# A change to a kernel

A Trainium2 kernel in raw Bass. Each change is traced through the code before it is run; then its result is given, and at the end why.

## The inputs

From the reference program:

~~~python
D_MODEL = 1024
BATCH = 1
SEQ = 256
DEPTH = 1
HEAD_DIM = 64
RWKV_HEADS = 6
RWKV_W = RWKV_HEADS * HEAD_DIM
D_DECAY_LORA = 64
D_AAA_LORA = 64
D_GATE_LORA = 128
RWKV_SPLITS = (RWKV_W, RWKV_W, RWKV_W, D_DECAY_LORA, D_AAA_LORA, D_GATE_LORA)
RWKV_COLS = sum(RWKV_SPLITS)
GN_EPS = 64e-5
NSA_Q_HEADS = 6
NSA_KV_GROUPS = 2
NSA_Q_PER_KV = NSA_Q_HEADS // NSA_KV_GROUPS
NSA_W = NSA_Q_HEADS * HEAD_DIM
NSA_KV_W = NSA_KV_GROUPS * HEAD_DIM
NSA_N_BRANCH = 3
NSA_SPLITS = (NSA_W,) + (NSA_KV_W,) * 6 + (NSA_Q_HEADS * NSA_N_BRANCH,)
NSA_COLS = sum(NSA_SPLITS)
CMP_LEN = 32
CMP_STRIDE = 16
CMP_HIDDEN = 128
SEL_LEN = 64
SEL_TOPK = 16
WINDOW = 512
Q_BLOCK = 64
FORCED_BONUS = 1e3
NEG_INF = -1e30
S5_GROUPS = 16
S5_CH = 16
S5_W = S5_GROUPS * S5_CH
S5_STATE = 64
DT_MIN = 0.001
DT_MAX = 0.1
D_MIX = RWKV_W + NSA_W + S5_W
N_IN = RWKV_COLS + NSA_COLS + S5_W
D_FF = 2816
CONV_W = 3
PLE_DIM = 256
NORM_EPS = 1e-6
DEPTH_2 = 2
N_POOL_LAYERS = DEPTH_2 // 2
ATTN_BLOCK = 128
def setup_inputs(seed=0):
    out = dict(first_inputs(seed))
    for name, value in second_inputs(seed + 1).items():
        if name != "x":
            out[name + "_2"] = value
    return out
def setup_inputs(seed=0):
    import zlib
    import numpy as np
    out = dict(_drawn_inputs(seed))
    spreads = {}
    factors = {'post_mix_norm': 3.738,
     'pre_ffn_norm': 3.498,
     'post_ffn_norm': 4.765,
     'rw_k_k': 7.73,
     'rw_k_a': 4.228,
     'rw_gn_w': 4.828,
     'rw_gn_b': 4.522,
     'cmp_pe_k': 64.0,
     'cmp_pe_v': 8.0,
     's5_lam_re': 64.0,
     's5_lam_im': 25.6,
     's5_log_dt': 26.544,
     's5_b_re': 36.896,
     's5_b_im': 35.752,
     's5_c_re': 36.808,
     's5_c_im': 36.28,
     'conv_b': 3.578,
     'ple_norm': 8.0,
     'ada_b_2': 3.27,
     'norm1_g_2': 7.089,
     'norm2_g_2': 4.892,
     'pool_scale_2': 3.654,
     'kv_norm_g_2': 8.0,
     'kv_ada_b_2': 8.0,
     'ffn_conv_b_2': 8.0}
    for name, (base, spread) in spreads.items():
        noise = np.random.default_rng([zlib.crc32(name.encode()), seed]).standard_normal(out[name].shape)
        drawn = base * np.exp(spread * noise) if base else spread * noise
        out[name] = __import__('jax').numpy.asarray(drawn.astype(out[name].dtype))
    for name, factor in factors.items():
        out[name] = (out[name] * factor).astype(out[name].dtype)
    return out
~~~

## The kernel

This version passes the check below. Parts that the changes do not touch are left out, as marked.

~~~python
import math
from contextlib import ExitStack
import concourse.bass as bass
from concourse import mybir
F32 = mybir.dt.float32
F32R = mybir.dt.float32r
ALU = mybir.AluOpType
ACT = mybir.ActivationFunctionType
AX = mybir.AxisListType
P = 128
T = 256
D = 1024
KT = D // P
FF = 2816
FT = FF // P
HD = 64
BANKS = 8
# ... lines 18 to 41 left out
class Ledger:
    def __init__(self, eng, own):
        self.eng, self.own, self.count, self.open = eng, own, {}, {}
    def emit(self, ins, signal=None, value=None):
        signal = signal or self.own
        ins.then_inc(signal, 1)
        self.count[signal.name] = value or self.count.get(signal.name, 0) + 1
        self.open[signal.name] = (signal, self.count[signal.name])
    def settle(self):
        for signal, value in self.open.values():
            self.eng.wait_ge(signal, value)
        self.open = {}
def two_block_kernel(nc, a, out):
    ctx = ExitStack()
    with ctx:
        sems = {}
        def sem(name):
            if name not in sems:
                sems[name] = ctx.enter_context(nc.semaphore(name))
            return sems[name]
# ... lines 62 to 85 left out
        par = sb("par", 6 * P + 8)
# ... lines 87 to 107 left out
        arena = place("arena", ARENA0, F32, 1, ARENA)[:, 0, :]
# ... lines 109 to 113 left out
        def parts(name, off, *dims):
            assert off + math.prod(dims) <= ARENA
            return place(name, ARENA0 + off, F32R, *dims)
        banks = ctx.enter_context(nc.psum_tensor("banks", [P, BANKS, 512], F32))
# ... lines 118 to 170 left out
        ring_hi = parts("ring_hi", HI0, HI_SLOTS, SLOT)
        act = at(0, FT, T)
        act_lo, act_hi = parts("act_lo", 0, FT, T), parts("act_hi", 13312, FT, T)
        early_hi = parts("early_hi", M0 + 6144, 2, SLOT)
        eT_lo = parts("eT_lo", 8192, KT, T)
        assert 13312 + FT * T <= HI0
        ct = at(5632, 2, 2, T)
# ... lines 178 to 187 left out
        hn2_lo, hn2_hi = parts("hn2_lo", 14400, KT, T), parts("hn2_hi", 16448, KT, T)
# ... lines 189 to 229 left out
        def col(name, i=0):
            return par[:, row0[name] + i:row0[name] + i + 1]
        def cols(name, n, i=0):
            return par[:, row0[name] + i:row0[name] + i + n]
# ... lines 234 to 248 left out
        for i, (c0, c1) in enumerate(((KC_COL, KC_COL + HD), (VC_COL, VC_COL + HD), (KS_COL, KS_COL + HD),
# ... lines 250 to 259 left out
        for f, nm in enumerate(("cmp_w1_k", "cmp_w1_v")):
            chunk_src["cmp", f] = [a[nm][0].rearrange("(k p) n -> p k n", p=P)]
# ... lines 262 to 264 left out
        for nm, w, n in (("out", w_out, 4), ("pin", a["pool_w_in_2"][0], 4), ("pout", a["pool_w_out_2"][0], 4),
                         ("pleg", a["w_ple_gate"][0], 4), ("kv", a["w_kv_2"], 24), ("dq", a["attn_w_q_2"][0], 12),
                         ("do", a["attn_w_o_2"][0], 4)):
            for i in range(n):
                chunk_src[nm, i] = k256(w, i)
                split.add((nm, i))
        ffn_up = [a["w_up"][0], a["ffn_w_up_2"][0], a["ffn_w_up_2"][1]]
        ffn_down = [a["w_down"][0], a["ffn_w_down_2"][0], a["ffn_w_down_2"][1]]
        for f in range(3):
            for i in range(11):
                for x, nm in enumerate(("ug", "uu")):
                    chunk_src[nm, f, i] = k256(ffn_up[f], 11 * x + i)
                    split.add((nm, f, i))
            for m in range(4):
                for i in range(3):
                    chunk_src["down", f, m, i] = k256(ffn_down[f], m, 8 * i, min(8 * i + 8, FT))
                    split.add(("down", f, m, i))
        chunk_no, split_no = {}, {}
        chunk_landed, chunk_used = {}, {}
        used_at = {}
        def chunk_flat(key):
            n = sum(src.shape[1] * src.shape[2] for src in chunk_src[key])
            s = chunk_no[key] % SLOTS
            if key in early:
                return ring[:, s, 0:n], ring_lo[:, s, 0:n], early_hi[:, early.index(key) % 2, 0:n]
            return (ring[:, s, 0:n], ring_lo[:, s, 0:n],
                    ring_hi[:, split_no[key] % HI_SLOTS, 0:n] if key in split_no else None)
        def chunk_view(key):
            flat = chunk_flat(key)[0]
            if len(chunk_src[key]) > 1:
                n = chunk_src[key][0].shape[2]
                whole = shaped(flat, KT, 256 // n, n)
                return [whole[:, :, i, :] for i in range(256 // n)]
            return [shaped(flat, *chunk_src[key][0].shape[1:])]
        job_no = {}
        psum_ready = sem("psum_ready")
# ... lines 301 to 308 stand in the diff
            while k < n:
                m = min(n - k, P - (r + k) % P)
                pieces.append((r + k, m, src[k:k + m, :]))
                k += m
        soon = [x for x in pieces if x[0] + x[1] <= 3 * P]
        later = [x for x in pieces if x not in soon]
        straddling = [x for x in later if x[0] < 3 * P]
        assert row0["conv_w"] <= 3 * P and not straddling
        soon_total, later_total = 16 * len(soon), 16 * len(later) + 16
        def proj_share(i):
            return (3, 3, 3, 3, 2, 2, 2, 0)[i % 8]
        conv_base = [0, 2 * FT, 3 * FT]
        landed = [sem(f"slot_landed{s}") for s in range(SLOTS)]
        setup_in, small_in = sem("setup_in"), sem("small_in")
        block = ctx.enter_context(nc.Block())
        INV = [("L2", 0, 1, None, 4), ("N2", 1, 0, None, 5), ("L4", 5, 4, None, 6), ("Y1", 4, 7, 7, 8),
               ("T8", 6, 8, 8, 0), ("T8t", 0, None, None, 1), ("Ya", 2, 0, None, 4), ("T16", 1, 4, 0, 5),
               ("T16t", 5, None, None, 6), ("Yb", 3, 5, None, 7), ("T32", 6, 7, 5, 9)]
        def tmat(i):
            return KEEP[3] if i == 9 else TM[i]
        @block.tensor
# ... lines 330 to 339 stand in the diff
                if key not in chunk_no:
                    slot = len(chunk_no) % SLOTS
                    chunk_no[key] = len(chunk_no)
                    landed_count[slot] += 16 * len(chunk_src[key])
                    chunk_landed[key] = (landed[slot], landed_count[slot])
                    if key in early:
                        pe.wait_ge(sem("early_lo"), early.index(key) + 1)
                    elif key in split:
                        split_no[key] = len(split_no)
                        pe.wait_ge(sem("lo_ready"), split_no[key] + 1)
                    else:
                        pe.wait_ge(*chunk_landed[key])
                used_at[key] = job_no[current[0]]
                chunk_used[key] = (psum_ready, used_at[key] + 1)
                if key in split or key in early:
                    k, n = KT if key in early else chunk_src[key][0].shape[1], 0
                    n = chunk_flat(key)[0].shape[1] // k
                    return [shaped(part, k, n) for part in chunk_flat(key)[1:]]
                return chunk_view(key)
            def copied(job):
                pe.wait_ge(*freed(job))
            def mm(o, l, r, start=True, stop=True, **k):
# ... lines 362 to 400 left out
            def first_tiles(rnd, jobs, x, ks=tuple(range(KT))):
                low, high = x
                todo = []
                for job, key, c0 in jobs:
                    b = opened(job)[:, 0:T]
                    todo.append((b, [v[:, :, c0:c0 + P] for v in chunk(key)]))
                for t, (b, (w_lo, w_hi)) in enumerate(todo):
                    for n, k in enumerate(ks):
# ... lines 409 to 412 left out
                for t, (b, (_, w_hi)) in enumerate(todo):
                    for n, k in enumerate(ks):
# ... lines 415 to 425 left out
            def projection(rnd, name, key, x, ms=None, ks=tuple(range(KT))):
                tiles = [((name, m), (key, m // 2), 128 * (m % 2)) for m in range(8)]
                first_tiles(rnd, tiles[:4], x, ks)
                for t in tiles[4:7]:
                    split_tile(*t, x)
                if ms is None:
                    split_tile(*tiles[7], x)
                    return
                b = opened(tiles[7][0])
# ... lines 435 to 438 left out
                w = chunk(tiles[7][1])
# ... lines 440 to 456 left out
            def ada(n=1):
                for _ in range(n):
                    if ada_left:
# ... lines 460 to 470 left out
                        ada_open.append(i)
# ... lines 472 to 479 left out
            turn(("par", 0), [stage[:, i, :] for i in range(3)])
# ... lines 481 to 485 left out
            turn(("par", 1), [stage[:, 3 + i, :] for i in range(3)] + [dt_wide[0:8, :]])
# ... lines 487 to 491 left out
            for x, nm in enumerate(("kc", "kd")):
                for i in range(4):
                    split_tile((nm, i), ("keys", 2 * x + i // 2), 128 * (i % 2), xz)
# ... lines 495 to 586 left out
            def compressed_values():
                for s in range(2):
                    pe.wait_ge(sem("cmp_probs"), s + 1)
                    turn(("ct", s), [csc[:, s, 3 * g:3 * g + 3, :].rearrange("p a b -> p (a b)") for g in range(2)])
                    copied(("ct", s))
# ... lines 592 to 659 left out
            for s in range(2):
                cut = slice(s * P, s * P + P)
                for x, src in enumerate((W[6], W[7], W[8], zs[:, 6:9, :])):
# ... lines 663 to 673 left out
                for k, (name, lw, rw, add, dst) in enumerate(INV):
                    for p in range(2):
# ... lines 676 to 678 left out
                        for c in range(3):
                            o = b[:, c * P:c * P + P]
                            if rw is None:
# ... lines 682 to 749 left out
                copied(("rt", s))
                for q in range(max(1, 4 * s), 4 * s + 4):
                    for c in range(3):
                        o = c * P + 32 * (q % 4)
                        last = mm(b[:, o:o + 32], ST[:, q - 1, c, :], W[9][:, c, 32 * q:32 * q + 32],
                                  start=False, stop=(q == 4 * s + 3), skip_group_check=True)
                close(last)
            for s in range(2):
                copied(("ol", s))
            for c in range(3):
                b = opened(("gm", c))
                close(mm(b[:, 0:T], head_mean[:, :], zs[:, c, :]))
            for c in range(3):
                pe.wait_ge(sem("gn_sq"), c + 1)
                b = opened(("gv", c))
                close(mm(b[:, 0:T], head_mean[:, :], zs[:, 3 + c, :]))
            ada(28)
            ada_columns()
            for i in range(2):
                copied(("glu", i))
            for c in range(3):
                copied(("oT", c))
# ... lines 772 to 778 stand in the diff
                for m in range(4):
                    outs = [opened(("down", f, 2 * m + i)) for i in range(2)]
                    if m == 3:
                        current_job = current[0]
                        b_ms = opened(("ms", ms[0]))
                        current[0] = current_job
                    for c in range(3):
                        if m == 3 and c:
                            mean_square_of(ms[0], b_ms, ms[1], (2 * c - 2, 2 * c - 1))
                        key = ("down", f, m, c)
                        w = chunk(key)
                        n = chunk_src[key][0].shape[1]
                        for i in range(2):
                            for k in range(n):
                                t = 8 * c + k
                                if m == 0 and i == 0:
                                    pe.wait_ge(sem("act_split"), FT * f + t + 1)
                                last = three_passes(outs[i][:, 0:T], [v[:, k, i * P:i * P + P] for v in w],
                                                    (act_lo[:, t, :], act_hi[:, t, :]), t == 0, t == FT - 1)
                            if c == 2:
                                close(last)
                        if c < 2:
# ... lines 801 to 803 left out
                            used_at[key] = job_no["down", f, 2 * m] - 0.5
# ... lines 805 to 908 left out
        def taker(eng):
            def take(job):
                eng.wait_ge(psum_ready, job_no[job] + 1)
                return bank_of(job)
# ... lines 913 to 917 left out
        def small_inputs(eng):
# ... lines 919 to 925 left out
            for ri, nm in enumerate(("s5_b_re", "s5_b_im")):
                eng.dma_start(bfull[:, ri], a[nm][0].rearrange("(j g) n c -> (g n) j c", g=2)).then_inc(small_in, 16)
            for ri, nm in enumerate(("s5_c_re", "s5_c_im")):
                for x in range(2):
                    eng.dma_start(cdup[:, ri, :, HD * x:HD * x + HD],
                                   a[nm][0].rearrange("(f g) c n -> (g c) f n", f=2)).then_inc(small_in, 16)
        @block.sync
        def _(sp):
# ... lines 934 to 939 left out
            for n, key in enumerate(order):
# ... lines 941 to 953 left out
        def _(pool):
# ... lines 955 to 1000 left out
            for hh, sl in enumerate(nsa_slopes(6)):
# ... lines 1002 to 1039 left out
            for j in range(8):
# ... lines 1041 to 1044 left out
                if j >= 2:
                    pool.wait_ge(psum_ready, job_no["y5", j - 2] + 1)
# ... lines 1047 to 1066 left out
        def _(dve):
            led = Ledger(dve, sem("dve_own"))
            v = nc.vector
            take0 = taker(dve)
            ada_jobs = sorted((n, job) for job, n in job_no.items() if job[0] == "adc")
            def modulation_before(job):
                while ada_jobs and ada_jobs[0][0] < job_no[job]:
# ... lines 1074 to 1077 left out
            def take(job):
                modulation_before(job)
                return take0(job)
            def placed(job):
                modulation_before(job)
                dve.wait_ge(*freed(job))
            def tt(o, x, y, op, signal=None, value=None):
                led.emit(v.tensor_tensor(o, x, y, op), signal, value)
            def ts(o, x, s1, op0, s2=None, op1=ALU.bypass, signal=None, value=None):
                led.emit(v.tensor_scalar(o, x, s1, s2, op0, op1) if s2 is not None else
                         v.tensor_scalar(o, x, s1, None, op0), signal, value)
            def stt(o, x, s, y, op0, op1, signal=None, value=None):
                led.emit(v.scalar_tensor_tensor(out=o, in0=x, scalar=s, in1=y, op0=op0, op1=op1), signal, value)
# ... lines 1091 to 1095 left out
            MUL, ADD, SUB = ALU.mult, ALU.add, ALU.subtract
            def low_part(n, low, x, high):
                dve.wait_ge(sem("x_high"), KT + n + 1)
                tt(low, x, high.bitcast(F32), SUB, sem("x_split"))
            led.emit(v.memset(stage[:, :, :], 0.0), sem("stage_clear"))
            led.emit(v.memset(eps_col, EPS), sem("stage_clear"))
            def norm_scale(i):
                placed(("ms", i))
# ... lines 1104 to 1108 left out
            def early_low(c):
                raw, low, high = chunk_flat(early[c])
                dve.wait_ge(sem("early_hi"), c + 1)
                tt(low, raw, high.bitcast(F32), SUB, sem("early_lo"))
            early_low(0)
            norm_scale(0)
            b = take(("par", 0))
            copy(par[:, 0:384], b[:, 0:384], *freed(("par", 0)))
            settle()
            for k in range(KT):
                stt(hn[:, k, :], h[:, k, :], col("pre_mix", k), rs[:, 1, :], MUL, MUL, sem("hn_ready"))
# ... lines 1120 to 1129 left out
            b = take(("par", 1))
            copy(par[:, 384:6 * P + 8], b[:, 0:392], *freed(("par", 1)))
# ... lines 1132 to 1134 left out
            stt(cond[:, :], cond[:, :], 1.0, cols("c", 8), ADD, MUL)
# ... lines 1136 to 1146 left out
            ts(z(4), z(4), MAGIC, SUB)
            settle()
            stt(z(5), z(4), -6.28125, z(3), MUL, ADD)
            settle()
            stt(z(5), z(4), -(2 * math.pi - 6.28125), z(5), MUL, ADD)
# ... lines 1152 to 1156 left out
            stt(z(6), z(5), math.pi / 2, z(6), ADD, ADD)
# ... lines 1158 to 1169 left out
            ts(z(15), z(9), 1.0, SUB)
# ... lines 1171 to 1177 left out
            tt(z(14), z(14), z(17), SUB)
# ... lines 1179 to 1182 left out
            for i in range(RW_TILES):
# ... lines 1184 to 1187 left out
                stt(zs[:, i, 1:T], b[:, 0:T - 1], col("mu", i), zs[:, i, 1:T], MUL, ADD, *freed(("rw", i)))
# ... lines 1189 to 1191 left out
            for ri, (x, y, op) in enumerate(((0, 1, SUB), (1, 0, ADD))):
# ... lines 1193 to 1202 left out
            placed(("gtok",))
# ... lines 1204 to 1231 left out
            def s5_y(j):
                b, q = take(("y5", j)), slice(32 * (j % 4), 32 * (j % 4) + 32)
                f = j // 4
                stt(ygel[q, f, :], uT[q, f, :], par[q, row0["s5_d"] + f:row0["s5_d"] + f + 1], b[q, 0:T], MUL, ADD,
                    *freed(("y5", j)))
            slopes6 = nsa_slopes(6)
            def nsa_bias(i):
# ... lines 1239 to 1241 left out
                if i >= 2:
                    dve.wait_ge(psum_ready, job_no["np", i - 2] + 1)
                stt(nsc[:, u, :, 0:nk], dist[:, s, 0:nk].unsqueeze(1).broadcast_to([P, 2, nk]), -slopes6[hh],
# ... lines 1245 to 1248 left out
            def nsa_out(i):
# ... lines 1250 to 1257 left out
                stt(o, b[:, 0:HD], nst[:, i % 4, 3, 0:1], o, MUL, ADD)
                settle()
                stt(o, b[:, HD:2 * HD], nst[:, i % 4, 3, 1:2], o, MUL, ADD, *freed(("nv", i)))
# ... lines 1261 to 1267 left out
            for j in range(8):
# ... lines 1269 to 1278 left out
                elif j == 3:
# ... lines 1280 to 1288 left out
                    for s in range(2):
                        tt(csc[:, s, :, 0:NCMP], csc[:, s, :, 0:NCMP], cst[:, s, 0, :].unsqueeze(2).broadcast_to([P, 6, NCMP]),
                           SUB, sem("cmp_shifted"))
                    nsa_bias(0)
                elif j == 4:
# ... lines 1294 to 1300 left out
                    for s in range(2):
                        stt(cst[:, s, 3, :], cst[:, s, 2, :], row_ok[:, s:s + 1], gate[:, s, 0::3], MUL, MUL)
# ... lines 1303 to 1306 left out
                    for s in range(2):
                        b = take(("ct", s))
                        if s:
                            dve.wait_ge(psum_ready, job_no["cpv", 0] + 1)
                        copy(cpt[0:96, :, :], shaped(b[0:96, 0:T], 2, P), *freed(("ct", s)))
# ... lines 1312 to 1316 left out
            for i in range(3, 12):
                nsa_round(i)
                if i == 5:
                    for m in range(2):
                        placed(("glu", 2 + m))
# ... lines 1322 to 1326 left out
                elif i == 6:
                    dve.wait_ge(sem("lora_tanh"), 2)
                    ts(zs[:, 10, :], zs[:, 10, :], 0.5, MUL, 0.5, ADD, signal=sem("lora_in"))
                    for c in range(3):
                        placed(("wp", c))
# ... lines 1332 to 1336 left out
                    tt(W[0], W[1], W[0], SUB, sem("logs"))
# ... lines 1338 to 1341 left out
                elif i == 7:
                    for c in range(3):
                        placed(("ap", c))
# ... lines 1345 to 1356 left out
                elif i == 9:
# ... lines 1358 to 1364 left out
                    for c in range(3):
                        stt(W[5][:, c, :], rr[:, c, :], col("r_k", c), kk_[:, c, :], MUL, MUL,
                            sem("bonus_in") if c == 2 else None)
                    tt(W[7], W[4], W[3], MUL)
                    stt(W[6].rearrange("p a b -> p (a b)"), W[4].rearrange("p a b -> p (a b)"), -1.0,
# ... lines 1370 to 1383 left out
            for s in range(2):
# ... lines 1385 to 1400 left out
                for name, _l, _r, add, to in INV:
                    b = take((name, s, 0))
                    if add is None:
# ... lines 1404 to 1415 left out
                for r in range(4):
                    q = 4 * s + r
                    if q < 7:
                        b = three(take(("H", s, r)))
                        for c in range(3):
                            o = ST[:, 0, c, :] if q == 0 else HB[:, r, c, :]
                            stt(o, b[:, c, :], Pend[:, c, q:q + 1], head_ones[:, :], MUL, MUL,
# ... lines 1423 to 1431 left out
                for r in range(4):
                    q = 4 * s + r
                    if 0 < q < 7:
                        b = three(take(("st", q)))
                        for c in range(3):
                            stt(ST[:, q, c, :], b[:, c, :], Pend[:, c, q:q + 1], HB[:, r, c, :], MUL, ADD,
                                *(freed(("st", q)) if c == 2 else (None, None)))
            for s in range(2):
                placed(("ol", s))
            for c in range(3):
                b = take(("gm", c))
                tt(zs[:, c, :], zs[:, c, :], b[:, 0:T], SUB, *freed(("gm", c)))
            for c in range(3):
                b = take(("gv", c))
                ts(zs[:, 6 + c, :], b[:, 0:T], GN_EPS, ADD, signal=freed(("gv", c))[0], value=freed(("gv", c))[1])
                settle()
                rec(zs[:, 6 + c, :], zs[:, 6 + c, :], sem("gn_rec"))
            for c in range(3):
                dve.wait_ge(sem("gn_root"), c + 1)
                stt(zs[:, c, :], zs[:, c, :], col("gn_w", c), zs[:, 6 + c, :], MUL, MUL)
                settle()
                stt(zs[:, c, :], zs[:, c, :], col("gn_b", c), W[11][:, c, :], ADD, ADD)
                settle()
                tt(hn[:, c, :], zs[:, c, :], W[10][:, c, :], MUL, sem("mix_rw"))
            for c in range(3):
                low_part(5 + c, hn_lo[:, c, :], hn[:, c, :], hn_hi[:, c, :])
            def add_normed(i, gain, y):
                norm_scale(i)
                for k in range(KT + 2):
                    settle()
                    if k < KT:
                        stt(y[:, k, :], y[:, k, :], col(gain, k), rs[:, 1, :], MUL, MUL)
                    if k >= 2:
                        tt(h[:, k - 2, :], h[:, k - 2, :], y[:, k - 2, :], ADD, sem("h_ready"))
# ... lines 1466 to 1501 stand in the diff
                        b = take(("down", f, m))
                        stt(h[:, m, :], b[:, 0:T], mc(f - 1, 5, m), h[:, m, :], MUL, ADD, *freed(("down", f, m)))
            def modulated(n, rnd, x, low, high, shift):
                for k in range(KT):
                    stt(x[:, k, :], h[:, k, :], gsc[:, 8 * n + k:8 * n + k + 1], rs[:, 1, :], MUL, MUL, sem("x_scaled"))
                for k in range(KT):
                    dve.wait_ge(sem("x_high"), KT * (rnd + 1) + k + 1)
                    stt(low[:, k, :], x[:, k, :], mod[:, shift + k:shift + k + 1], high[:, k, :].bitcast(F32), ADD, SUB,
                        sem("x_split"))
            add_normed(1, "post_mix", yb)
            norm_scale(2)
            for k in range(KT):
                stt(hn[:, k, :], h[:, k, :], col("pre_ffn", k), rs[:, 1, :], MUL, MUL, sem("hn_ready"))
            for k in range(KT):
                low_part(8 + k, hn_lo[:, k, :], hn[:, k, :], hn_hi[:, k, :])
            for n, (l, sc, gn) in enumerate(((0, 1, cols("norm1", 8)), (0, 4, cols("norm2", 8)), (2, 1, cols("kv_norm", 8)),
                                             (1, 1, cols("norm1", 8, 8)), (1, 4, cols("norm2", 8, 8)))):
                c0 = 48 * l + 8 * sc
                stt(gsc[:, 8 * n:8 * n + 8], mod[:, c0:c0 + 8], 1.0, gn, ADD, MUL, sem("gains"))
            ffn(0)
            dve.wait_ge(sem("late_consts"), 1)
# ... lines 1523 to 1538 left out
            for k in range(KT):
                stt(eb[:, k, :], eb[:, k, :], col("ple_norm", k), rs[:, 1, :], MUL, MUL)
            settle()
            for m in range(8):
                placed(("pg", m))
                stt(yb[:, m, :], yb[:, m, :], 1.0, eb[:, m, :], ADD, MUL)
            settle()
            for m in range(8):
                stt(h[:, m, :], yb[:, m, :], 0.5, h[:, m, :], MUL, ADD, sem("h_ready"))
            norm_scale(5)
            modulated(0, 3, hn, hn_lo, hn_hi, 0)
            for gq in range(4):
                for i in range(2):
                    placed(("pi", 2 * gq + i))
# ... lines 1553 to 1561 left out
                for i in range(2):
                    tt(pu[:, 2 * gq + i, :], src[:, i, :], pu[:, 2 * gq + i, :], SUB, sem("pooled"))
                settle()
            for m in range(8):
                placed(("pp", m))
                low_part(32 + m, eT_lo[:, m, :], eT[:, m, :], hn_hi[:, m, :])
            for m in range(8):
                b = take(("po", m))
                stt(h[:, m, :], b[:, 0:T], mc(0, 2, m), h[:, m, :], MUL, ADD, *freed(("po", m)))
# ... lines 1571 to 1579 left out
            def dil_bias(i):
                hh, s, u = i // 2, i % 2, i % 2
                nk = P * (s + 1)
                if i >= 2:
                    dve.wait_ge(psum_ready, job_no["dp", i - 2, s] + 1)
                for job, brs in (("da", (0, 1)), ("db", (2,))):
                    b = take((job, i))
                    for br in brs:
                        last = br != 0
                        o = T * (br % 2)
                        stt(dsc[:, u, br * nk:br * nk + nk], bdist[:, br, s, 0:nk], -float(slopes48[16 * br + hh]),
# ... lines 1591 to 1594 left out
            def dil_out(i):
                hh, s, u = i // 2, i % 2, i % 2
                if s:
                    b = take(("dp", i, 1))
                    if i >= 2:
                        dve.wait_ge(psum_ready, job_no["dy", i - 2] + 1)
# ... lines 1601 to 1612 left out
            for m in range(8):
                placed(("dt", m // 2))
                low_part(64 + m, hn_lo[:, m, :], hn[:, m, :], hn_hi[:, m, :])
            for m in range(8):
                b = take(("dw", m))
                stt(h[:, m, :], b[:, 0:T], mc(1, 2, m), h[:, m, :], MUL, ADD, *freed(("dw", m)))
# ... lines 1619 to 1624 left out
            for k in range(KT):
                stt(hn[:, k, :], h[:, k, :], col("final", k), rs[:, 1, :], MUL, MUL, sem("hn_ready"))
# ... lines 1627 to 1630 left out
        def _(act_):
            led = Ledger(act_, sem("act_own"))
            take0 = taker(act_)
            sum_jobs = sorted((n, job) for job, n in job_no.items() if job[0] == "ada")
            settle = led.settle
            def af(o, x, func=ACT.Identity, signal=None, value=None, **k):
                led.emit(nc.scalar.activation(o, x, func, **k), signal, value)
            def sums_before(job):
                while sum_jobs and sum_jobs[0][0] < job_no[job]:
                    aj = sum_jobs.pop(0)[1]
                    b = take0(aj)
                    if aj[1] >= 2:
                        act_.wait_ge(psum_ready, job_no["adc", aj[1] - 2] + 1)
                    af(sums[:, aj[1] % 2, :], b, ACT.Identity, *freed(aj))
# ... lines 1645 to 1647 left out
            def reach(job):
                sums_before(job)
                while high_done[0] < len(split_order):
                    n = high_done[0]
                    key = split_order[n]
                    before = [split_order[n - HI_SLOTS]] if n >= HI_SLOTS else []
                    earlier = before + chunk_order[max(0, chunk_no[key] - SLOTS):max(0, chunk_no[key] - SLOTS + 1)]
                    if any(used_at[x] >= job_no[job] for x in earlier) or job_no[job] <= job_no["ol", 1]:
                        break
                    if n == 0:
                        act_.wait_ge(psum_ready, job_no["ol", 1] + 1)
                    for x in before:
                        act_.wait_ge(*chunk_used[x])
                    act_.wait_ge(*chunk_landed[key])
                    raw, _, high = chunk_flat(key)
                    af(high, raw, ACT.Identity, sem("hi_ready"))
                    high_done[0] += 1
            def take(job):
                reach(job)
                return take0(job)
            def gone(job):
                reach(job)
                act_.wait_ge(*freed(job))
            def high_part(x_hi, x, **k):
                af(x_hi, x, ACT.Identity, sem("x_high"), **k)
            act_.wait_ge(sem("stage_clear"), 2)
            stage_rows(act_, soon[1::2], sem("soon_in"))
# ... lines 1675 to 1683 left out
            def root(i):
                b = take(("ms", i))
                af(rs[:, 0, :], b[:, 0:T], ACT.Sqrt, *freed(("ms", i)), bias=eps_col)
            squares(hn, lambda k: act_.wait_ge(*freed(("xT", k // 2))))
            def early_high(c):
                if c >= 2:
                    act_.wait_ge(*chunk_used[early[c - 2]])
                act_.wait_ge(*chunk_landed[early[c]])
                raw, _, high = chunk_flat(early[c])
                af(high, raw, ACT.Identity, sem("early_hi"))
            stage_rows(act_, later[1::2], sem("later_in"))
            act_.dma_start(dt_rows[0:8, :], a["s5_log_dt"].rearrange("l (j g) -> (l j) g", g=2)).then_inc(sem("later_in"), 16)
# ... lines 1696 to 1698 left out
            for k in range(KT):
                act_.wait_ge(sem("hn_ready"), k + 1)
                high_part(hn_hi[:, k, :], hn[:, k, :])
            af(cond[:, :], cols("c", 8), ACT.Tanh, sem("cond_tanh"), scale=0.5)
            act_.wait_ge(*freed(("par", 1)))
            af(s5v[:, 0, :], cols("log_dt", 8), ACT.Exp, sem("s5_dt"))
            act_.wait_ge(sem("s5_lr"), 1)
            af(s5v[:, 2, :], s5v[:, 1, :], ACT.Exp)
            act_.wait_ge(sem("s5_angle"), 1)
            af(s5v[:, 7, :], s5v[:, 5, :], ACT.Sin, sem("theta_ready"))
            af(s5v[:, 8, :], s5v[:, 6, :], ACT.Sin, sem("theta_ready"))
            act_.wait_ge(sem("derived"), 1)
            def rw(i):
                b = take(("rw", i))
                af(zs[:, i, :], b[:, 0:T], ACT.Identity, sem("shift_own"), scale=omm(i))
            def q_(i):
                b = take(("q", i))
                af(qT[:, i, :], b[:, 0:T], ACT.Identity, *freed(("q", i)), scale=0.125)
            def vtok_(s):
                b = take(("vtok", s))
                af(vtok[:, s, :], b[:, 0:T], ACT.Identity, *freed(("vtok", s)))
            def kc_(i):
                b = take(("kc", i))
                af(kcs[0:64, i, :], b[0:64, 0:T])
                af(kcs[64:128, i, 0:T - 1], b[64:128, 1:T], ACT.Identity, *freed(("kc", i)))
            def kd_(i):
                b = take(("kd", i))
                af(kd[:, i, :], b[:, 0:T], ACT.Identity, *freed(("kd", i)))
            def u_(i):
                b = take(("u", i))
                af(uT[:, i, :], b[:, 0:T], ACT.Identity, *freed(("u", i)))
            def gtok_(_):
                b = take(("gtok",))
                af(gate[:, :, :].rearrange("p a b -> p (a b)"), b[:, 0:36], ACT.Tanh, *freed(("gtok",)), scale=0.5)
# ... lines 1733 to 1736 left out
            for c, readers in enumerate(by_chunk):
# ... lines 1738 to 1741 left out
            act_.wait_ge(*freed(("rw", 9)))
            af(zs[0:64, 9, :], zs[0:64, 9, :], ACT.Tanh, sem("lora_tanh"))
            act_.wait_ge(*freed(("rw", 10)))
            af(zs[:, 10, :], zs[:, 10, :], ACT.Tanh, sem("lora_tanh"), scale=0.5)
            b = take(("cmq",))
            act_.wait_ge(sem("tables"), 2)
            for i in range(4):
                q = slice(32 * i, 32 * i + NCMP)
                af(chid[q, :], b[q, 0:P], ACT.Identity, *(freed(("cmq",)) if i == 3 else (None, None)))
            b = shaped(take(("cmph",))[:, 0:P], 4, 32)[:, :, 0:NCMP]
            af(hid[:, 0:2, 0:NCMP], b[:, 0:2, :], ACT.Gelu_apprx_tanh)
            af(hidv[:, :, :, 0:NCMP], b[:, 2:4, :].unsqueeze(2).broadcast_to([P, 2, 3, NCMP]), ACT.Gelu_apprx_tanh,
               *freed(("cmph",)))
            b = take(("kcT",))
            af(kcT[:, :, :], shaped(b[:, 0:30], 2, NCMP), ACT.Identity, *freed(("kcT",)))
            for s in range(2):
                reach(("cs", 1, 1))
                act_.wait_ge(sem("cmp_shifted"), s + 1)
                af(csc[:, s, :, 0:NCMP], csc[:, s, :, 0:NCMP], ACT.Exp, sem("cmp_exp"))
            def nsa_exp(i):
                s, u = i // 6, i % 2
                nk = P * (s + 1)
                reach(("ns", i))
                act_.wait_ge(sem("nsa_max"), i + 1)
                for br in range(2):
                    af(nsc[:, u, br, 0:nk], nsc[:, u, br, 0:nk], ACT.Exp, sem("nsa_probs") if br else None,
                       bias=nst[:, i % 4, 0, br:br + 1], accum_out=nst[:, i % 4, 1, br:br + 1])
            def nsa_copy(i):
                s, u = i // 6, i % 2
                b = take(("np", i))
                if i >= 2:
                    act_.wait_ge(psum_ready, job_no["nv", i - 2] + 1)
                af(npt[:, u].rearrange("p (a b) c -> p a b c", a=2)[:, :, 0:s + 1, :],
                   shaped(b, 2, 2, P)[:, :, 0:s + 1, :], ACT.Identity, *freed(("np", i)))
            nsa_exp(0)
            for i in range(12):
# ... lines 1778 to 1780 left out
                if i == 2:
                    for f in range(2):
                        for j in range(4 * f, 4 * f + 4):
                            reach(("y5", j))
                            act_.wait_ge(*freed(("y5", j)))
                        af(ygel[:, f, :], ygel[:, f, :], ACT.Gelu_apprx_tanh, sem("ygel_ready"))
                elif i == 5:
                    for m in range(2):
                        b = take(("glu", 2 + m))
                        af(s5g[:, m, :], b[:, 0:T], ACT.Tanh, *freed(("glu", 2 + m)), scale=0.5)
                elif i == 6:
                    for c in range(3):
                        b = take(("wp", c))
                        af(W[0][:, c, :], b[:, 0:T], ACT.Tanh, *freed(("wp", c)), scale=0.5, bias=hw0(c))
                elif i == 7:
                    for c in range(3):
                        b = take(("ap", c))
                        af(W[3][:, c, :], b[:, 0:T], ACT.Tanh, *freed(("ap", c)), scale=0.5, bias=ha0(c))
                    for c in range(3):
                        b = take(("gp", c))
                        af(W[10][:, c, :], b[:, 0:T], ACT.Identity, *freed(("gp", c)))
                    reach(("gp", 2))
                    act_.wait_ge(sem("logs"), 1)
                    af(W[2], W[1], ACT.Exp, sem("exps"), scale=-1.0)
                    af(W[0], W[0], ACT.Exp, sem("exps"))
                    af(W[1], W[1], ACT.Exp, sem("exps"))
                elif i == 8:
                    reach(("kks", 2))
                    act_.wait_ge(sem("kk_rec"), 1)
                    af(W[5], W[5], ACT.Sqrt, sem("kk_root"))
            for c in range(3):
                b = take(("oT", c))
                high_part(hn_hi[:, 3 + c, :], b[:, 0:T])
                af(hn[:, 3 + c, :], b[:, 0:T], ACT.Identity, *freed(("oT", c)))
# ... lines 1815 to 1817 left out
            for s in range(2):
                for x in range(4):
                    b = take(("tk", s, x))
                    o = AM[:, :, 0, :] if x == 0 else tok4[:, x]
                    af(o, shaped(b[:, 0:384], 3, P), ACT.Identity, *freed(("tk", s, x)))
                for name, _l, _r, add, dst_ in INV:
                    if add is not None:
                        continue
                    b = take((name, s, 1))
                    af(tmat(dst_)[:, 1], shaped(b[:, 0:384], 3, P), ACT.Identity, *freed((name, s, 1)))
                b = take(("au", s, 1))
                af(AU[:, :, :, HD:P], shaped(b[:, 0:384], 3, 2, HD), ACT.Identity, *freed(("au", s, 1)))
                b = take(("ol", s))
                af(zs[:, 0:3, s * P:s * P + P], shaped(b[:, 0:384], 3, P), ACT.Identity, *freed(("ol", s)))
            for c in range(3):
                reach(("gm", c))
                act_.wait_ge(*freed(("gm", c)))
                af(zs[:, 3 + c, :], zs[:, c, :], ACT.Square, sem("gn_sq"))
            reach(("gv", 2))
            for c in range(3):
                act_.wait_ge(sem("gn_rec"), c + 1)
                af(zs[:, 6 + c, :], zs[:, 6 + c, :], ACT.Sqrt, sem("gn_root"))
            reach(("gv", 2))
            for c in range(3):
                act_.wait_ge(sem("mix_rw"), c + 1)
                high_part(hn_hi[:, c, :], hn[:, c, :])
            def out_squares(jobs, y):
                sqrt_table()
                for k, job in enumerate(jobs):
                    b = take(job)
                    af(sqb[:, k, :], b[:, 0:T], ACT.Square, sem("squares") if k % 2 else None)
                    af(y[:, k, :], b[:, 0:T], ACT.Identity, *freed(job))
            def h_at(n):
                return lambda k: act_.wait_ge(sem("h_ready"), 8 * n + k + 1)
            def modulate(n, high, x, sh):
                for k in range(KT):
                    act_.wait_ge(sem("x_scaled"), 8 * n + k + 1)
                    high_part(high[:, k, :], x[:, k, :], bias=mod[:, sh + k:sh + k + 1])
# ... lines 1856 to 1879 stand in the diff
            root(2)
            for k in range(KT):
                act_.wait_ge(sem("hn_ready"), 8 + k + 1)
                high_part(hn_hi[:, k, :], hn[:, k, :])
            ffn(0)
            out_squares([("down", 0, m) for m in range(8)], yb)
            root(3)
            for k in range(KT):
                act_.wait_ge(sem("h_ready"), 8 + k + 1)
                high_part(hn_hi[:, k, :], h[:, k, :])
            out_squares([("pl", m) for m in range(8)], eb)
            root(4)
            for m in range(8):
                b = take(("pg", m))
                af(yb[:, m, :], b[:, 0:T], ACT.Tanh, *freed(("pg", m)), scale=0.5)
            squares(hn, h_at(2))
            root(5)
            modulate(0, hn_hi, hn, 0)
            for m in range(8):
                b = take(("pi", m))
                af(pu[:, m, :], b[:, 0:T], ACT.Identity, *freed(("pi", m)))
            for m in range(8):
                b = take(("pp", m))
                high_part(hn_hi[:, m, :], b[:, 0:T], scale=col("pool_scale", m))
                af(eT[:, m, :], b[:, 0:T], ACT.Identity, *freed(("pp", m)), scale=col("pool_scale", m))
# ... lines 1905 to 1912 left out
            def projected(c):
                u = c % 2
                for br in range(3):
                    for i in range(2):
                        b = take(("dk", c, br, i))
                        yield af(dk[:, u, 2 * br + i, :], b[:, 0:T], ACT.Identity, *freed(("dk", c, br, i)))
                for br in range(3):
                    for s in range(2):
                        b = take(("dv", c, br, s))
                        yield af(dv[:, u, s, br, :], b[:, 0:T], ACT.Identity, *freed(("dv", c, br, s)))
                for br in range(3):
                    for i in range(2):
                        b = take(("dq", c, br, i))
                        yield af(dq[:, u, 2 * br + i, :], b[:, 0:T], ACT.Identity, *freed(("dq", c, br, i)),
                                 scale=0.125)
            for _ in projected(0):
                pass
            def dil_exp(i):
                s, u = i % 2, i % 2
                n = 3 * P * (s + 1)
                reach(("db", i))
                act_.wait_ge(sem("dil_max"), i + 1)
                af(dsc[:, u, 0:n], dsc[:, u, 0:n], ACT.Exp, sem("dil_probs"), bias=dst[:, i % 4, 0:1],
                   accum_out=dst[:, i % 4, 1:2])
            dil_exp(0)
            for i in range(32):
                b = take(("dp", i, 0))
                if i >= 2:
                    act_.wait_ge(psum_ready, job_no["dy", i - 2] + 1)
                af(dpt[:, i % 2, 0:3, :], shaped(b[:, 0:384], 3, P), ACT.Identity, *freed(("dp", i, 0)))
# ... lines 1943 to 1948 left out
            for j in range(4):
# ... lines 1950 to 1952 left out
                af(hn[:, 2 * j:2 * j + 2, :], shaped(b, 2, T), ACT.Identity, *freed(("dt", j)))
# ... lines 1954 to 1959 left out
            for s in range(2):
                b = take(("fin", 2 * s + 1))
                af(outt[:, s, 512:1024], b, ACT.Identity, *freed(("fin", 2 * s + 1)))
# ... lines 1963 to 1984 left out
~~~

## The check

Each version is built for the chip and then run in the instruction-level simulator with its race detector on. The run must end, and the outputs must be finite and agree with the reference within bounds. A version can fail by a data race, a semaphore race, a deadlock, NaN or inf, wrong values, a read of memory that it has not written, or a refusal by the build. The simulator fills memory that was never written with NaN and refuses most reads of bytes that still belong to an earlier tile.

## Change 1, to the kernel above

~~~diff
--- before.py
+++ after.py
@@ -301,8 +301,15 @@
         bank_free = [sem(f"bank_free{b}") for b in range(BANKS)]
         def bank_of(job):
             return banks[:, job_no[job] % BANKS, :]
+        free_rank = {}
+        def given_back(job):
+            if job[0] == "ug" and job[1] == 0:
+                return sem("act_split"), job[2] + 1
+            if job[0] == "uu" and job[1] > 0:
+                return sem("act_split"), FT * job[1] + job[2] + 1
+            return None
         def freed(job):
-            return bank_free[job_no[job] % BANKS], job_no[job] // BANKS + 1
+            return given_back(job) or (bank_free[job_no[job] % BANKS], free_rank[job])
         pieces = []
         for name, src in vecs:
             r, n, k = row0[name], src.shape[0], 0
@@ -330,10 +337,15 @@
         def _(pe):
             landed_count = [0] * SLOTS
             current = [None]
+            job_list, ranks = [], [0] * BANKS
             def opened(job):
                 n = job_no[job] = len(job_no)
+                job_list.append(job)
                 if n >= BANKS:
-                    pe.wait_ge(bank_free[n % BANKS], n // BANKS)
+                    pe.wait_ge(*freed(job_list[n - BANKS]))
+                if not given_back(job):
+                    ranks[n % BANKS] += 1
+                    free_rank[job] = ranks[n % BANKS]
                 current[0] = job
                 return banks[:, n % BANKS, :]
             def chunk(key):
@@ -772,7 +784,8 @@
             projection(0, "out", "out", (hn_lo, hn_hi), (1, sqb), (3, 4, 5, 6, 7, 0, 1, 2))
             down_used = [0]
             def ffn(f, first, ms):
-                tiles = [((nm, f, j), (nm, f, j // 2), 128 * (j % 2)) for j in range(FT) for nm in ("ug", "uu")]
+                tiles = [((nm, f, 2 * i + x), (nm, f, i), 128 * x) for i in range(FT // 2) for nm in ("ug", "uu")
+                         for x in range(2)]
                 first_tiles(first, tiles[:4], (hn_lo, hn_hi))
                 for t in tiles[4:]:
                     split_tile(*t, (hn_lo, hn_hi))
@@ -1466,36 +1479,45 @@
             def ffn(f):
                 W0, B0, n = (row0["conv_w"], row0["conv_b"], 44) if f == 0 else \
                     (row0["fconv_w"] + 66 * (f - 1), row0["fconv_b"] + 22 * (f - 1), 22)
+                def in_psum(j):
+                    return bank_of(("ug", f, j))[:, T:2 * T] if f == 0 else bank_of(("uu", f, j))[:, 0:T]
                 def product(j):
                     u = j % 2
                     dve.wait_ge(sem("gate_act"), FT * f + j + 1)
-                    other = ct[:, u, 1, :] if f == 0 else take(("uu", f, j))[:, 0:T]
-                    tt(act[:, j, :], other, ct[:, u, 0, :], MUL)
-                    tt(act_hi[:, j, :], other, ct[:, u, 0, :], MUL, *((sem("act_ready"),) if f == 0 else freed(("uu", f, j))))
+                    if f:
+                        take(("uu", f, j))
+                    else:
+                        placed(("uu", f, j))
+                    other, y = ct[:, u, 1 if f == 0 else 0, :], in_psum(j)
+                    tt(act_hi[:, j, :], other, y, MUL)
+                    tt(y, other, y, MUL, sem("act_ready"))
                 def act_low(j):
-                    tt(act_lo[:, j, :], act[:, j, :], act_hi[:, j, :].bitcast(F32), SUB, sem("act_split"))
-                parts = ("ug", "uu") if f == 0 else ("ug",)
-                for j in range(FT):
-                    bs = []
-                    for x, nm in enumerate(parts):
-                        bs.append(take((nm, f, j)))
-                        dve.wait_ge(sem("conv_own"), conv_base[f] + len(parts) * j + x + 1)
-                        t = ct[:, j % 2, x, :]
-                        w = W0 + n + 22 * x + j
-                        stt(t[:, 1:T], bs[x][:, 0:T - 1], par[:, w:w + 1], t[:, 1:T], MUL, ADD)
-                    settle()
-                    for x, nm in enumerate(parts):
-                        t = ct[:, j % 2, x, :]
-                        w = W0 + 22 * x + j
-                        stt(t[:, 2:T], bs[x][:, 0:T - 2], par[:, w:w + 1], t[:, 2:T], MUL, ADD, *freed((nm, f, j)))
-                    if j > 1:
-                        act_low(j - 2)
-                    if j:
-                        product(j - 1)
-                settle()
-                act_low(FT - 2)
-                product(FT - 1)
-                settle()
+                    dve.wait_ge(sem("act_ready"), FT * f + j + 1)
+                    tt(act_lo[:, j, :], in_psum(j), act_hi[:, j, :].bitcast(F32), SUB, sem("act_split"))
+                def convolved(x, j, between=None):
+                    nm = ("ug", "uu")[x]
+                    b = take((nm, f, j))
+                    dve.wait_ge(sem("conv_own"), conv_base[f] + (4 * (j // 2) + 2 * x + j % 2 if f == 0 else j) + 1)
+                    t = ct[:, j % 2, x, :]
+                    w = W0 + 22 * x + j
+                    stt(t[:, 1:T], b[:, 0:T - 1], par[:, w + n:w + n + 1], t[:, 1:T], MUL, ADD)
+                    first_tap = led.count["dve_own"]
+                    if between is not None:
+                        act_low(between)
+                    dve.wait_ge(sem("dve_own"), first_tap)
+                    stt(t[:, 2:T], b[:, 0:T - 2], par[:, w:w + 1], t[:, 2:T], MUL, ADD,
+                        *((sem("conv_done"),) if f == 0 and x == 0 else freed((nm, f, j))))
+                for j in range(0, FT, 2):
+                    convolved(0, j, j - 1 if j else None)
+                    convolved(0, j + 1)
+                    if f == 0:
+                        convolved(1, j)
+                    product(j)
+                    if f == 0:
+                        convolved(1, j + 1, j)
+                    else:
+                        act_low(j)
+                    product(j + 1)
                 act_low(FT - 1)
                 if f:
                     for m in range(8):
@@ -1856,24 +1878,31 @@
             def ffn(f):
                 W0, B0, n = (row0["conv_w"], row0["conv_b"], 44) if f == 0 else \
                     (row0["fconv_w"] + 66 * (f - 1), row0["fconv_b"] + 22 * (f - 1), 22)
-                parts = ("ug", "uu") if f == 0 else ("ug",)
-                def own(j):
-                    for x, nm in enumerate(parts):
-                        b = take((nm, f, j))
-                        if j >= 2:
-                            act_.wait_ge(*((sem("act_ready"), j - 1) if f == 0 else freed(("uu", f, j - 2))))
-                        w, bc = W0 + 2 * n + 22 * x + j, B0 + 22 * x + j
-                        af(ct[:, j % 2, x, :], b[:, 0:T], ACT.Identity, sem("conv_own"), scale=par[:, w:w + 1],
-                           bias=par[:, bc:bc + 1])
+                def own(x, j):
+                    b = take((("ug", "uu")[x], f, j))
+                    if j >= 2:
+                        act_.wait_ge(sem("act_ready" if x or f else "gate_act"), FT * f + j - 1)
+                    w, bc = W0 + 2 * n + 22 * x + j, B0 + 22 * x + j
+                    af(ct[:, j % 2, x, :], b[:, 0:T], ACT.Identity, sem("conv_own"), scale=par[:, w:w + 1],
+                       bias=par[:, bc:bc + 1])
                 def gated(j):
-                    act_.wait_ge(*freed(("ug", f, j)))
+                    reach(("uu", f, j))
                     t = ct[:, j % 2, 0, :]
-                    af(t, t, ACT.Gelu_apprx_tanh if f == 0 else ACT.Silu, sem("gate_act"))
-                for j in range(FT):
-                    own(j)
-                    if j:
-                        gated(j - 1)
-                gated(FT - 1)
+                    if f == 0:
+                        act_.wait_ge(sem("conv_done"), j + 1)
+                        af(bank_of(("ug", f, j))[:, T:2 * T], t, ACT.Gelu_apprx_tanh, sem("gate_act"))
+                    else:
+                        act_.wait_ge(*freed(("ug", f, j)))
+                        af(t, t, ACT.Silu, sem("gate_act"))
+                for j in range(0, FT, 2):
+                    own(0, j)
+                    own(0, j + 1)
+                    gated(j)
+                    if f == 0:
+                        own(1, j)
+                    gated(j + 1)
+                    if f == 0:
+                        own(1, j + 1)
             out_squares([("out", m) for m in range(8)], yb)
             root(1)
             squares(hn, h_at(0))
~~~

### Trace

1. Hunks in order.
- `free_rank`, `given_back`, `freed`: bank accounting. `ug` of f=0 and `uu` of f>0 are freed by `act_split`; every other job by `bank_free[b]` at a rank.
- `opened`: waits on `freed(job_list[n - BANKS])` and fills `ranks`.
- PE `ffn`: tile order becomes ug0, ug1, uu0, uu1, ug2, ug3, uu2, uu3 and so on.
- DVE `ffn`: `in_psum`, `product`, `act_low`, `convolved`. It touches PSUM halves, `ct`, `act_hi`, `act_lo`, `dve_own`, the new `conv_done`, and `act_ready` for every f. `act` is no longer written and the `settle()` calls go.
- ACT `ffn`: `own(x, j)` and `gated(j)`, the latter writing gelu to `[:, T:2*T]` of the ug bank.

2. Bank ranks. Does skipping jobs leave a wait that another increment can meet? Let job n have a bank with ranks counted to r before it. `opened` waits `freed` of n-8, then gives n rank r+1 only if `given_back` is empty. If n is ug(0,j), the job n+8 waits `act_split` j+1 and takes rank r+1 itself. Its consumer increments after its own `psum_ready`, hence after n was opened and closed. So `bank_free` still rises one job at a time, and the emitted `value` equals the rank. `free_rank` is filled in the tensor block, which stands before the other engines' blocks. Closed.

3. Who emits each release? f=0: ug second tap emits `sem("conv_done")`, and no instruction emits its bank. `act_low` emits `act_split` number j+1. uu emits `freed(("uu", 0, j))`, a `bank_free`. f>0: ug emits `bank_free`; uu is released by `act_split` FT*f+j+1. No job is both released and skipped.

4. Counts. `conv_own` for f=0: ACT emits own(0,j), own(0,j+1), own(1,j), own(1,j+1). DVE waits for `4*(j//2)+2x+j%2`, plus 1: for pair 0 that is 1, 2, 3, 4; for j=10 and 11, 21, 22, 23, 24; for 20 and 21, 41 to 44. The total of 44 equals `conv_base[1]`. For f>0 it is 44+j+1 and 66+j+1. `gate_act` and `act_ready` each give 22 per f, matching `FT * f + j + 1`. `act_low` runs 0 (in convolved(1,1,0)), 1 (in convolved(0,2,1)), 2, ..., 21 after the loop, so `act_split` also counts in order.

5. First trips for f=0: can the engines block each other? ACT does own(0,0), own(0,1), then gated(0) waits `conv_done` 1. DVE convolved(0,0) needs `conv_own` 1, convolved(0,1) needs 2: both issued. ACT then gives gelu 0, own(1,0), gated(1) on `conv_done` 2, own(1,1). DVE: convolved(1,0) on `conv_own` 3, product(0) on `gate_act` 1, convolved(1,1) on 4 with act_low(0) between, product(1). Next ACT own(0,2) waits `gate_act` 1 and DVE convolved(0,2) waits `conv_own` 5. own(1,2) waits `act_ready` 1 from product(0), issued earlier. No cycle.

6. PE against banks. One pair of j is four jobs, so n-8 is two pairs back. ug4 waits `act_split` 1, ug5 waits 2; act_low(1) sits in convolved(0,2), before any take of ug4. uu4 waits the bank of uu0. At the end the last eight jobs are ug18, ug19, uu18, uu19, ug20, ug21, uu20, uu21; `down` 0 and 1 wait `act_split` 19 and 20, `down` 4 and 5 wait 21 and 22. None of these needs a down result. For f>0, uu4 waits `act_split` FT*f+1, after product(0), which needs ug0, ug1 and uu0. Closed.

7. `reach` and the weight halves. Chunks still appear as ug i, uu i, ug i+1. The last use of chunk ug i is now ug(2i+1), of uu i is uu(2i+1). `first_tiles` still needs exactly the two chunks ug 0 and uu 0 before its first close. For the ug and uu jobs, `reach` only waits `chunk_used` of jobs numbered below the job at hand. reach(ug 2i+2) may wait for uu(2i+1), whose bank depends on uu(2i-3), whose ACT and DVE work is already issued. The new `reach(("uu", f, j))` in `gated` waits at most on earlier jobs. The pool lines are left out; the order they follow is unchanged.

8. PSUM operands. Gelu output is fp32 into PSUM, legal for ScalarE. `tt(act_hi, other, y)` has `other` in SBUF and `y` in PSUM; `act_low` has `in_psum(j)` in PSUM and `act_hi` in SBUF. The Trainium skill's PSUM page allows VectorE one tensor input from PSUM and 4-byte writes, so all three hold. The half T:2T of 512 fp32 is inside the bank, and ACT writes it before DVE reads it.

9. Bank collision? That page says two engines on one bank and quadrant collide even at disjoint columns. On bank ug(0,j): PE closes, ACT own reads, DVE waits `conv_own` and runs both taps, ACT waits `conv_done`, DVE waits `gate_act`, PE's next job waits `act_split`. It is a chain. While ACT writes ug(j), DVE is on ug(j+1) or a uu bank. For uu of f>0 only PE and DVE touch the bank. Closed.

10. DVE reading its own writes. The skill's Vector page says the drain does not make a same-engine read-after-write safe. Second tap reads `t` from the first: `dve.wait_ge(sem("dve_own"), first_tap)`. `product` at f=0 reads `ct[:, u, 1, :]` from the second uu tap: is a settle missing? `placed(("uu", f, j))` waits that tap's `bank_free`. `act_low` reads `y` and `act_hi`: it waits `act_ready`, raised by the second `tt`; `act_hi` comes from the one in front, and the queue is strict FIFO per the PSUM page, which concerns queueing. Completion order is also relied on by `sem("bonus_in") if c == 2 else None`, an observation rather than a rule, but the printed signal is of the same kind. The second `tt` overwrites `y` after the first read it: a write after a read at equal addresses, with no wait between the two.

11. `ct` reuse. own(0,j) at f=0 overwrites slot j%2 after `gate_act` j-1, that is gated(j-2), the last reader since gelu left for PSUM. own(1,j) waits `act_ready` j-1, after product(j-2). f>0 uses `act_ready` FT*f+j-1 for silu's slot. First trips of a later f follow the down sums. Closed.

12. Removed settles. `gsc` is read in `modulated` after a printed `settle()` in the PLE part. `h` in the f>0 tail follows ms jobs built from it. Tap columns stay `w + n` then `w`, so values do not change; `act_lo` shares offset 0 with the abandoned `act`, so nothing reads stale bytes there.

13. Weighing. No fault found. The riskiest access is `product` at f=0 reading the uu convolution with no settle, closed by `placed(("uu", f, j))`; next is `act_hi` in `act_low` resting on in-order completion. `led.count["dve_own"]` also needs the semaphore to keep its given name. The forecast is a pass.

Verdict before the run: it passes the check (chance of passing: 85 in 100).

### Result

The version passed the check. It also gave the right result on a Trainium2 chip.

## Why change 1 passed

A near version failed with a data race:

~~~text
RaceCondition: Single-core race (core 0)
READ(arena) without proper synchronization with prior op WRITE(arena) which is DVE instruction #505, but this READ is only synchronized with DVE instructions through #504.
[cut]
~~~

From that version to this one:

~~~diff
--- before.py
+++ after.py
@@ -1487,4 +1487,6 @@
                     if f:
                         take(("uu", f, j))
+                    else:
+                        placed(("uu", f, j))
                     other, y = ct[:, u, 1 if f == 0 else 0, :], in_psum(j)
                     tt(act_hi[:, j, :], other, y, MUL)
~~~

The weakest place is `product` at f == 0. It reads `ct[:, u, 1, :]`, which the second uu tap, a Vector instruction just ahead, wrote in place. The old loop ordered that read by a `settle()` before the product; the change removes those calls.

In `convolved` the only wait on `dve_own` is for `first_tap`, and the second tap follows it. `gate_act` says that ScalarE's gelu is done, not that the second uu tap is. The order comes from `placed(("uu", f, j))`: it waits `freed(("uu", 0, j))`, the `bank_free` value that the second uu tap itself raises.

The near version lacks that `else` branch. Its message has a read of arena synchronized through DVE #504 with the write #505 open. With `between` None, first and second uu tap are adjacent, so #504 and #505 are likely those taps and the reader likely the first `tt` of `product(j)` at even j; the cut message does not name the reader.

The deciding rule: the drain after each op does not make a same-engine read-after-write safe, as the Trainium skill's Vector page says, and for the checker a wait that covers the producer, or an explicit drain, is needed. The passing version also ran right on the chip; no chip run of the near version is shown.

The trace in hindsight. The forecast was right. Step 10 decided it: it asked whether a settle was missing and closed that with `placed(("uu", f, j))`.

Step 2 is false in "takes rank r+1 itself": ug0's successor on the bank is ug4, also given back, so it takes no rank. Only ug18 to ug21 are followed by ranked jobs (down 0, 1, 4, 5). The count still holds.

Step 9 is false in "DVE is on ug(j+1) or a uu bank": while gelu 1 writes ug1's bank, `product(0)` can read ug0's. The banks differ, so nothing collides.

The pass settles step 10's doubt about `act_hi` for the checker; the message's "through" also counts cumulatively. Step 7 on the pool order and step 12 on `h` rest on left-out lines.

To carry over. When a change removes `settle()` calls around back-to-back Vector instructions, check for each read of a just-written buffer that some wait or explicit drain covers the last writer, not merely the instruction before it.
